# Transformer stack with mLSTM mixer, routed experts, gMLP and attention

A Trainium2 kernel in Tile, and a series of changes to it. Each change is traced through the code, then its result is given.

The kernel keeps a 512-token, 1024-feature activation in `xT`, features on partitions, and runs a mixer, routed experts and later stages over it. `Stream` loads weights into raw tiles by DMA from the sync engine and splits them into high and low float32r parts; `mm3` forms each product as three TensorE matmuls into the PSUM tiles `p0` to `p2`, `q0` and `q1`. Generators in `self.bg` are advanced by `self.step()` once per unit of `group`, so the `mlstm` heads are traced among the projection matmuls. `scales` fills columns 0 to 15 of `self.mod`, and each step of `ada(16, 48)` fills one further column, adding `ada_b` after every eighth. Dependencies follow the order in which instructions are traced, and with `bufs=1` a tile takes its slot once the earlier tile of its tag is released.

## The inputs

The reference program's inputs, by name, type and shape:

~~~text
x: float32 [1, 512, 1024]
c: float32 [1, 1024]
ada_w: float32 [1, 1024, 6144]
ada_b: float32 [1, 6144]
norm1_g: float32 [1, 1024]
w_in: float32 [1, 1024, 2056]
conv_w: float32 [1, 4, 512]
conv_b: float32 [1, 512]
w_q: float32 [1, 4, 128, 128]
w_k: float32 [1, 4, 128, 128]
b_igate: float32 [1, 4]
b_fgate: float32 [1, 4]
mlstm_norm_g: float32 [1, 512]
mlstm_skip: float32 [1, 512]
w_pool: float32 [1, 4, 128, 128]
b_pool: float32 [1, 512]
pool_scale: float32 [1, 512]
w_out: float32 [1, 1024, 1024]
norm2_g: float32 [1, 1024]
w_router_group: float32 [1, 1024, 4]
b_router_group: float32 [1, 4]
w_router_expert: float32 [1, 1024, 32]
b_router_expert: float32 [1, 32]
w_expert_gate: float32 [1, 32, 1024, 512]
w_expert_up: float32 [1, 32, 1024, 512]
w_expert_down: float32 [1, 32, 512, 1024]
final_g: float32 [1024]
a_norm_2: float32 [1, 1024]
a_w_in_2: float32 [1, 1024, 2048]
a_v_norm_2: float32 [1, 1024]
a_w_sp_2: float32 [1, 8, 128, 128]
a_b_sp_2: float32 [1, 8, 128]
a_w_out_2: float32 [1, 1024, 1024]
ffn_norm_2: float32 [2, 1024]
ffn_w_gu_2: float32 [2, 1024, 5632]
ffn_w_down_2: float32 [2, 2816, 1024]
kv_norm_2: float32 [1024]
kv_w_2: float32 [1024, 2048]
b_norm_2: float32 [1, 1024]
b_w_q_2: float32 [1, 1024, 1024]
b_lambda_2: float32 [1, 4, 64]
b_subln_2: float32 [1, 128]
b_w_o_2: float32 [1, 1024, 1024]
final_norm_2: float32 [1024]
~~~

## The kernel

This version passes the check below. Parts that the changes do not touch are left out, as marked.

~~~python
import math
from contextlib import ExitStack
import numpy as np
import concourse.bass as bass
import concourse.bacc as bacc
import concourse.tile as tile
from concourse import mybir
from concourse.bass_utils import run_bass_kernel_spmd
F32 = mybir.dt.float32
F32R = mybir.dt.float32r
I32 = mybir.dt.int32
AF = mybir.ActivationFunctionType
OP = mybir.AluOpType
AX = mybir.AxisListType
S = 512
D = 1024
NT = 4
DT = 8
NH = 4
NE = 32
FF = 2816
EPS = 1e-6
LAM0 = 0.8 - 0.6 * math.exp(-0.3 * 1)
NEG = -1.0e30
BIG = 1 << 20
FSL = (12, 10)
NOVER = 8
def _chunks(w, kts, c0, n=512):
    return np.concatenate([w[k * 128:(k + 1) * 128, c0:c0 + n] for k in kts], axis=1)
def _col(v):
    return np.ascontiguousarray(np.reshape(v, (-1, 128)).T)
COLS = {}
# ... lines 33 to 39 left out
NCOL = _n
SMALL = {}
# ... lines 42 to 45 left out
NSMALL = _n
# ... lines 47 to 74 left out
COFF, CARR = _consts()
def _row_consts():
    pair = np.arange(96, dtype=np.float32)
    thr = 128.0 * (1 + np.arange(96) // 32)
    return np.concatenate([pair, thr, np.arange(1, NOVER + 1)]).astype(np.float32)[None, :]
# ... lines 80 to 83 left out
    def add2(name, arr):
        names.append(("w2", len(w2), name))
        w2.append(arr)
    def add1(name, arr):
        names.append(("w1", len(w1), name))
        w1.append(arr)
# ... lines 90 to 100 left out
    def full(name, w, groups):
        for g in range(groups):
            for h in range(2):
                add2(f"{name}{g}_{h}", _chunks(w, range(4 * h, 4 * h + 4), 512 * g))
# ... lines 105 to 157 left out
class Stream:
    PAIRS = (("w0", "w1"), ("w2", "w3"), ("t0", "t1"), ("t2", "t3"))
    def __init__(self, K, order):
        self.K, self.order = K, order
        self.loaded = self.split = self.next = self.free = 0
        self.raw, self.pair, self.turn, self.rturn = {}, {}, 0, 0
        self.done = set()
        self.ahead, self.npair = 0, 2
        self.stop = self.hold = len(order)
    def fill(self):
        while self.free in self.done:
            self.done.remove(self.free)
            self.free += 1
        while self.loaded < self.stop:
            i = self.loaded
            ap, n, kind, nraw, gain = self.order[i]
            if i >= self.free + nraw:
                break
            self.rturn %= nraw
            t = self.K.sb(f"r{self.rturn}", [128, 2048])
            self.rturn += 1
            self.K.nc.sync.dma_start(t[:, :n], ap)
            self.raw[i] = t
            self.loaded += 1
    def _split(self, i):
        ap, n, kind, _, gain = self.order[i]
        K = self.K
# ... lines 185 to 201 left out
    def get(self):
        i = self.next
        self.next += 1
        self.run(i)
        return self.pair.pop(i)
    def run(self, i=-1):
        while self.split < len(self.order):
            j, kind = self.split, self.order[self.split][2]
            if j > i and (j >= self.loaded or j >= self.hold or len(self.pair) > (self.ahead if kind == "expert" else min(self.ahead, 1)) - (i < 0)):
                break
            self._split(j)
            self.split += 1
            self.fill()
        self.fill()
class Kern:
    def __init__(self, ctx, tc, ap, where):
        self.tc, self.nc, self.ap, self.where = tc, tc.nc, ap, where
        self.pool = ctx.enter_context(tc.tile_pool(name="sb", bufs=1))
        self.pp = ctx.enter_context(tc.tile_pool(name="ps", bufs=1, space=bass.MemoryType.PSUM))
        self.dr = ctx.enter_context(tc.tile_pool(name="dr", bufs=1, space=bass.MemoryType.DRAM))
# ... lines 222 to 226 left out
    def sb(self, tag, shape, dtype=F32, bufs=1):
        self.uid += 1
        return self.pool.tile(shape, dtype, name=f"{tag}_{self.uid}", tag=tag, bufs=bufs)
    def ps(self, i):
        self.uid += 1
        return self.pp.tile([128, 2, 512], F32, name=f"p{i}_{self.uid}", tag=f"p{i}", bufs=1)
    def bank(self, i):
        self.uid += 1
        return self.pp.tile([128, 512], F32, name=f"q{i}_{self.uid}", tag=f"q{i}", bufs=1)
    def banks4(self, i=None):
        if i is None:
            i = self.half
        self.half = 1 - i
        if i == 0:
            a, b = self.ps(0), self.ps(1)
            return [a[:, 0], a[:, 1], b[:, 0], b[:, 1]]
        a = self.ps(2)
        return [a[:, 0], a[:, 1], self.bank(0), self.bank(1)]
    def mm(self, out, l, r, start, stop):
        self.nc.tensor.matmul(out, lhsT=l, rhs=r, start=start, stop=stop)
    def mm3(self, out, l, r, start, stop):
        (lh, ll), (rh, rl) = l, r
        self.mm(out, lh, rh, start, False)
        self.mm(out, lh, rl, False, False)
        self.mm(out, ll, rh, False, stop)
    def act(self, out, in_, f=AF.Copy, **kw):
        return self.nc.scalar.activation(out, in_, f, **kw)
    def tt(self, out, a, b, op):
        return self.nc.vector.tensor_tensor(out=out, in0=a, in1=b, op=op)
    def ts(self, out, a, s1, s2=None, op0=OP.mult, op1=None):
        if s2 is None:
            return self.nc.vector.tensor_scalar(out, a, s1, None, op0=op0)
        return self.nc.vector.tensor_scalar(out, a, s1, s2, op0=op0, op1=op1)
    def stt(self, out, a, s, b, op0, op1, **kw):
        return self.nc.vector.scalar_tensor_tensor(out, a, s, b, op0=op0, op1=op1, **kw)
    def tpairs(self):
        r = []
        for i in range(4):
            t = self.sb(f"t{i}", [128, 2, 2, S], F32R)
            r += [(t[:, 0, 0], t[:, 0, 1]), (t[:, 1, 0], t[:, 1, 1])]
        return r
    def slot(self, i, shape, dtype=F32):
        return self.sb(f"a{i}", shape, dtype)
    def bc(self, ap, o, n):
        return bass.AP(tensor=ap.tensor, offset=ap.offset + o, ap=[[0, 128], [1, n]])
    def const(self, name):
        o, n = COFF[name]
        return self.cst[:, o:o + n]
    def col(self, name, i=0, n=1):
        o = COLS[name] + i
        return self.cols[:, o:o + n]
    def small_w(self, name, o, n):
        o += SMALL[name]
        return self.small[:, o:o + n]
# ... lines 281 to 291 left out
    def bcast_cols(self, out, cols, n):
        for i in range(n):
            self.nc.tensor.transpose(out[:, i * 128:(i + 1) * 128], cols[:, i:i + 1].to_broadcast([128, 128]),
                                     self.const("ident"))
    def stats_add(self, x, dt, tag="sqacc", scale=1.0):
        if dt == 0:
            self.sq[tag] = self.sb(tag, [128, S])
            self.act(self.sq[tag], x, AF.Square, scale=scale)
        else:
            t = self.sb("sqt", [128, S], bufs=2)
            self.act(t, x, AF.Square, scale=scale)
            self.tt(self.sq[tag], self.sq[tag], t, OP.add)
    def sums(self, out, tag="sqacc"):
        for t in range(NT):
            self.mm(out[:, t:t + 1], self.sq[tag][:, t * 128:(t + 1) * 128], self.const("ones")[:, :1], True, True)
    def rstd(self, bank, tag="sqacc"):
        self.sums(bank, tag)
        ms = self.sb("ms", [128, NT])
        self.ts(ms, bank[:, :NT], 1.0 / D, EPS, OP.mult, OP.add)
        return self.rsqrt(ms, NT, "rs")
    def spread(self, bank, y):
        self.bcast_cols(bank, y, NT)
        r = self.sb("rstdB", [128, S])
        self.act(r, bank)
        return r
    def stats_done(self, bank, rcol=None):
        y = self.rstd(bank)
        if rcol is not None:
            self.nc.vector.tensor_copy(rcol, y)
        return self.spread(bank, y)
# ... lines 322 to 332 left out
    def split_scaled(self, hi, lo, x, g):
        self.act(hi, x, AF.Copy, scale=g)
        self.stt(lo, x, g, hi, OP.mult, OP.subtract)
    def split(self, hi, lo, x):
        self.act(hi, x)
        self.tt(lo, x, hi, OP.subtract)
    def step(self):
        for g in list(self.bg):
            try:
                next(g)
            except StopIteration:
                self.bg.remove(g)
    def drain(self):
        while self.bg:
            self.step()
    def group(self, specs, acts, banks, weights_stationary=True, start=True, stop=True):
        for ci, kts in enumerate(specs):
            wh, wl = self.ws.get()
            units = [(i, o) for i in range(len(kts)) for o in range(4)]
            if ci == len(specs) - 1 and stop:
                units = [(i, o) for o in range(4) for i in range(len(kts))]
            for i, o in units:
                kt = kts[i]
                st = start and ci == 0 and i == 0
                sp = stop and ci == len(specs) - 1 and i == len(kts) - 1
                if weights_stationary:
                    c = slice(i * 512 + o * 128, i * 512 + o * 128 + 128)
                    self.mm3(banks[o], (wh[:, c], wl[:, c]), acts[kt], st, sp)
                else:
                    c, r = slice(o * 128, o * 128 + 128), slice(i * 512, i * 512 + 512)
                    self.mm3(banks[o], (acts[kt][0][:, c], acts[kt][1][:, c]), (wh[:, r], wl[:, r]), st, sp)
                self.step()
    def order(self):
        o = []
        def w(name, nraw=4, gain=None):
            k, i = self.where[name]
            o.append((self.ap[k][i], 2048 if k == "w2" else 1024, "split", nraw, gain))
# ... lines 370 to 387 left out
        def full(name, gs, gain=None):
            for g in gs:
                for h in range(2):
                    w(f"{name}{g}_{h}", 2, None if gain is None else (gain, 4 * h))
# ... lines 392 to 440 left out
    def ada_buf(self, k):
        return self.ada_t[k % 4 // 2][:, k % 2]
    def ada_fill(self, most=48):
        done, k = self.ada_n
        while k < min(most, 48, done + 4):
            self.nc.sync.dma_start(self.ada_buf(k), self.ap["w_ada"][k])
            k += 1
        self.ada_n[1] = k
    def load_late(self):
        self.nc.sync.dma_start(self.cst[:, 256:], self.ap["consts"][:, 256:])
        self.nc.sync.dma_start(self.small, self.ap["small"])
    def tmp(self):
        return self.sb("ht", [128, S], bufs=2)
    def mixer(self):
        nc = self.nc
        xT = self.xT
        for dt in range(DT):
            self.stats_add(xT[:, dt], dt)
        self.crow = self.sb("E", [128, D], bufs=2)
        b = self.ps(0)
        for i in range(2):
            self.mm(b[:, i], self.const("ones")[0:1, :], self.c1[:, i * 512:(i + 1) * 512], True, True)
        nc.vector.tensor_copy(self.crow, b.rearrange("p a b -> p (a b)"))
        A1 = self.sb("A1", [128, 8])
        def scales(j):
            self.modulation(self.mod[:, j:j + 1])
            self.modulation(self.mod[:, 8 + j:9 + j])
            m = self.mod[:, j:j + 9:8]
            self.tt(m, m, self.cols[:, COLS["ada_b"] + j:COLS["ada_b"] + j + 9:8], OP.add)
            self.stt(A1[:, j:j + 1], self.mod[:, j:j + 1], 1.0, self.col("norm1_g", j), OP.add, OP.mult)
        y = self.rstd(self.bank(0))
        scales(0)
# ... lines 473 to 475 left out
        for j in range(DT):
            if j < 2:
                self.tt(xr[j], xT[:, j], rB, OP.mult)
            else:
                nc.gpsimd.tensor_tensor(out=xr[j], in0=xT[:, j], in1=rB, op=OP.mult)
        hl = self.tpairs()
        banks = self.banks4(0) + self.banks4(1)
        def operand(j):
            kw = dict(scale=A1[:, j:j + 1], bias=self.mod[:, 8 + j:9 + j])
            t = self.tmp()
            self.act(hl[j][0], xr[j], AF.Identity, **kw)
            self.act(t, xr[j], AF.Identity, **kw)
            return t
        w = self.ws.get()
        t = operand(0)
        self.tt(hl[0][1], t, hl[0][0], OP.subtract)
        scales(1)
        t = operand(1)
        for j in range(DT):
            wh, wl = w
            if j < 6:
                scales(j + 2)
            if j < 7:
                w = self.ws.get()
                self.tt(hl[j + 1][1], t, hl[j + 1][0], OP.subtract)
            if j < 6:
                t = operand(j + 2)
            if j == 3:
                self.load_late()
            if j == 7:
                self.ws.ahead = 1
                self.ws.run()
            for o in (4, 5, 6, 7, 0, 1, 2, 3):
                c = slice(o * 128, o * 128 + 128) if o < 4 else slice(512, 548) if o == 4 else slice(548 + (o - 5) * 128, 676 + (o - 5) * 128)
                out = banks[o][:36] if o == 4 else banks[o]
                self.mm3(out, (wh[:, c], wl[:, c]), hl[j], j == 0, j == 7)
        gs = self.sb("gs", [36, S])
        self.act(gs, banks[4][:36])
        pr = [self.slot(10 + i, [128, 2, S]) for i in range(2)]
        praw, pw = [pr[0][:, 0], pr[0][:, 1], pr[1][:, 0]], pr[1][:, 1]
        for g in range(3):
            self.act(praw[g], banks[5 + g])
        vtt = [self.slot(4 + i, [128, 2, 2, 257]) for i in range(2)]
        vT = [vtt[t // 2][:, t % 2] for t in range(NT)]
        for t in vtt:
            nc.vector.memset(t[:, :, :, 128:129], 1.0)
        uct = [self.slot(i, [128, 2, S]) for i in range(2)]
        uc = [uct[h // 2][:, h % 2] for h in range(NH)]
        plt = [self.slot(2 + i, [128, 2, S]) for i in range(2)]
        pooled = [plt[g // 2][:, g % 2] for g in range(4)]
        ct = {}
        def tap(o):
            ct[o] = self.tmp()
            self.act(ct[o], banks[o], AF.Identity, scale=self.col("conv_w", 12 + o), bias=self.col("conv_b", o))
        def taps(o):
            t = ct[o]
            for k in (2, 1, 0):
                d = 3 - k
                self.stt(t[:, d:], banks[o][:, :S - d], self.col("conv_w", 4 * k + o), t[:, d:], OP.mult, OP.add)
        def silu(o):
            self.act(uc[o], ct[o], AF.Silu)
        def pool(g, raw):
            P = nc.gpsimd
            src = raw
            for k in range(g + 1):
                dst = pw if (g - k) % 2 == 0 else pooled[g]
                d = 1 << k
                P.tensor_tensor(out=dst[:, d:], in0=src[:, d:], in1=src[:, :S - d], op=OP.add)
                P.tensor_copy(dst[:, :d], src[:, :d])
                src = dst
            ic = COFF["invc"][0] + 16 * g
            out = pooled[g]
            P.tensor_scalar(out[:, 16:], src[:, 16:], 1.0 / (2 << g), None, op0=OP.mult)
            P.tensor_tensor(out=out[:, :16], in0=src[:, :16], in1=self.cst[:, ic:ic + 16], op=OP.mult)
            P.tensor_tensor(out=out, in0=out, in1=raw, op=OP.subtract)
        def side():
            g = self.gate_rows(gs)
            tap(0)
            next(g)
            taps(0)
            tap(1)
            next(g)
            taps(1)
            next(g)
            silu(0)
            silu(1)
            tap(2)
            tap(3)
            for _ in g:
                pass
            for _ in range(17):
                yield
            taps(2)
            taps(3)
            silu(2)
            silu(3)
            for g in range(3):
                pool(g, praw[g])
        self.bg.append(side())
        vb = self.banks4(1)
        self.group(self.HALVES, hl, vb, weights_stationary=False)
        for t in range(NT):
            v = vb[t].rearrange("p (a b e) -> p a b e", a=2, b=2)
            for i in range(2):
                self.act(vT[t][:, :, 129 * i:129 * i + 128], v[:, :, i])
        wh, wl = self.ws.get()
        p3 = self.ps(0)[:, 0]
        for k in range(8):
            c = slice(k * 128, k * 128 + 128)
            self.mm3(p3, (wh[:, c], wl[:, c]), hl[k], k == 0, k == 7)
        self.act(praw[0], p3)
        pool(3, praw[0])
        self.gate_cols()
        qk = []
        for h in range(NH):
            b = self.ps((h + 1) % 2)
            self.mm(b[:, 0], self.small_w("w_q", h * 128, 128), uc[h], True, True)
            self.mm(b[:, 1], self.small_w("w_k", h * 128, 128), uc[h], True, True)
            t = self.slot(6 + h, [128, 2, S])
            self.act(t[:, 0], b[:, 0], AF.Copy, scale=128.0 ** -0.5)
            self.act(t[:, 1], b[:, 1])
            qk.append((t[:, 0], t[:, 1]))
        bp = self.sb("bp", [128, 4])
        self.tt(bp, self.col("b_pool", 0, 4), self.col("pool_scale", 0, 4), OP.mult)
        def pool_out(g):
            b = self.ps(g % 2)[:, 0]
            self.mm(b, self.small_w("w_pool", g * 128, 128), pooled[g], True, True)
            self.act(pooled[g], b, AF.Identity, scale=self.col("pool_scale", g), bias=bp[:, g:g + 1])
        for g in range(3):
            pool_out(g)
        ada = self.ada(16, 48)
        yl = [None] * 8
        so = []
        self.pooled_done = False
        self.bg.append(self.mlstm(qk, vT, uc, so, yl, ada))
        ob = self.banks4(0)
        self.group(self.HALVES, hl, ob)
        sot = self.slot(10, [128, 2, S])
        so += [sot[:, 0], sot[:, 1], self.small_w("w_q", 0, S), self.small_w("w_k", 0, S)]
        for o in range(4):
            self.act(so[o], ob[o], AF.Sigmoid)
        for i in (2, 3):
            t = self.sb(f"t{i}", [128, 2, 2, S], F32R)
            yl[2 * i], yl[2 * i + 1] = (t[:, 0, 0], t[:, 0, 1]), (t[:, 1, 0], t[:, 1, 1])
        pool_out(3)
        for g in range(4):
            self.split(*yl[4 + g], pooled[g])
            self.step()
        self.pooled_done = True
        for g in range(2):
            bk = self.banks4(0)
            self.group(([4, 5, 6, 7],), yl, bk)
            for o in range(4):
                d = 4 * g + o
                self.stt(xT[:, d], bk[o], self.mod[:, 16 + d:17 + d], xT[:, d], OP.mult, OP.add)
        self.drain()
        self.G2 = self.sb("G2", [128, 8])
        self.stt(self.G2, self.mod[:, 24:32], 1.0, self.col("norm2_g", 0, 8), OP.add, OP.mult)
        self.h2t = [self.slot(i, [128, 2, S]) for i in range(4)]
        h2 = [self.h2t[dt // 2][:, dt % 2] for dt in range(DT)]
        def logits(dt):
            self.mm(self.lT[:36], self.small_w("w_r", dt * 36, 36), h2[dt], dt == 0, dt == 7)
        def shift():
            while self.ada_n[0] < 40:
                next(ada)
                yield
            self.lT = self.ps(0)[:, 0]
            sb = self.ps(1)
            for dt in range(DT):
                self.mm(sb[:, 0, :36], self.mod[:, 32 + dt:33 + dt].to_broadcast([128, 128]), self.small_w("w_r", dt * 36, 36), dt == 0, dt == 7)
            self.tt(self.rbias, self.rbias, sb[:, 0, :36], OP.add)
            yield
            shb = self.ps(1)
            for dt in range(DT):
                nc.tensor.transpose(shb[:, dt // 4, (dt % 4) * 128:(dt % 4) * 128 + 128], self.mod[:, 32 + dt:33 + dt].to_broadcast([128, 128]),
                                    self.const("ident"))
            self.shift = self.slot(8, [128, D])
            self.act(self.shift, shb.rearrange("p a b -> p (a b)"))
            yield
            for dt in range(4):
                logits(dt)
                yield
        for g in range(2):
            bk = self.banks4(g)
            if g == 1:
                self.bg.append(shift())
            self.group(([0, 1, 2, 3],), yl, bk)
            self.drain()
            for o in range(4):
                d = 4 * g + o
                self.stt(xT[:, d], bk[o], self.mod[:, 16 + d:17 + d], xT[:, d], OP.mult, OP.add)
                self.act(h2[d], xT[:, d], AF.Copy, scale=self.G2[:, d:d + 1])
                self.stats_add(xT[:, d], d)
                if g == 1:
                    logits(d)
        self.ada_gf = ada
        self.ws.ahead, self.ws.npair = 3, 4
    def modulation(self, out):
        t = self.ada_buf(self.ada_n[0])
        self.stt(t, t, 1.0, self.crow, OP.mult, OP.mult, accum_out=out)
        self.ada_n[0] += 1
        self.ada_fill()
    def ada(self, c0, c1):
        for c in range(c0, c1):
            self.modulation(self.mod[:, c:c + 1])
            if c % 8 == 7:
                m = self.mod[:, c - 7:c + 1]
                self.tt(m, m, self.col("ada_b", c - 7, 8), OP.add)
            yield
    def gate_rows(self, gs):
        nc = self.nc
        t = self.sb("E", [4, 2, S], bufs=2)
        fg, a = t[:, 0], t[:, 1]
        b, c = self.sb("W", [4, S], bufs=2), self.sb("W", [4, S], bufs=2)
        ig = gs[0:4]
        self.ts(ig, ig, self.gb[:, 0:1], None, OP.add)
        self.act(a, gs[32:36])
        self.ts(fg, a, self.gb[:, 1:2], None, OP.add)
        self.act(a, fg, AF.Abs)
        self.act(a, a, AF.Exp, scale=-1.0)
        yield
        self.ts(b, a, 1.0, None, OP.add)
        self.act(c, b, AF.Ln)
        yield
        self.stt(a, b, -1.0, a, OP.add, OP.subtract)
        self.act(b, c, AF.Exp, scale=-1.0)
        yield
        self.tt(a, a, b, OP.mult)
# ... lines 704 to 712 left out
        self.tt(fg, b, a, OP.subtract)
        self.td = self.sb("totd", [4, NH, NT])
        self.tt(self.td, self.const("ident")[:4, :4].unsqueeze(2).to_broadcast([4, NH, NT]),
                b[:, 127::128].unsqueeze(1).to_broadcast([4, NH, NT]), OP.mult)
    def gate_cols(self):
        nc = self.nc
        tr = self.bank(1)
        for t in range(NT):
            s = slice(t * 128, t * 128 + 128)
            nc.tensor.transpose(tr[:, 4 * t:4 * t + 4], self.gi[:, s], self.const("ident")[:4, :4])
            nc.tensor.transpose(tr[:, 16 + 4 * t:20 + 4 * t], self.gm[:, s], self.const("ident")[:4, :4])
        self.mm(tr[:, 32:48], self.const("ones")[:4, :], self.td.rearrange("p h c -> p (h c)"), True, True)
        g = self.sb("gcols", [128, 48])
        self.act(g, tr[:, :48])
        self.colx = self.sb("colx", [128, NT, NT, NH])
        tot = g[:, 32:48].rearrange("p (h c) -> p c h", h=NH)
        for j in range(NT):
            nc.vector.tensor_copy(self.colx[:, j, j], g[:, 4 * j:4 * j + 4])
            for c in range(j + 1, NT):
                self.tt(self.colx[:, j, c], self.colx[:, j, c - 1], tot[:, c - 1], OP.add)
        self.em = self.sb("em", [128, 16])
        self.act(self.em, g[:, 16:32], AF.Exp, scale=-1.0)
    def mlstm(self, qk, vT, uc, so, yl, ada):
        nc = self.nc
        num = [None] * NH
        Pa, Pb = self.slot(11, [128, 2, S]), self.sb("gs", [128, 256])
        P = [Pa[:, 0], Pa[:, 1, :384], Pb, Pa[:, 1, 384:]]
        sq = self.sb("msq", [128, NH, NT])
        dn = self.sb("mdn", [128, NH, NT])
        scl = self.sb("mscl", [128, NH, NT])
        def scores(h, j, bm):
            n = S - 128 * j
            sp = self.bank((j + 1) % 2)
            self.mm(sp[:, :n], qk[h][1][:, j * 128:(j + 1) * 128], qk[h][0][:, j * 128:], True, True)
            W = self.sb("W", [128, S], bufs=2)
            self.stt(W[:, :128], bm[:, j * 128:(j + 1) * 128], self.colx[:, j, j, h:h + 1], self.const("mneg"), OP.add, OP.add)
            self.act(W[:, :128], W[:, :128], AF.Exp)
            for c in range(j + 1, NT):
                self.act(W[:, (c - j) * 128:(c - j + 1) * 128], bm[:, c * 128:(c + 1) * 128], AF.Exp,
                         bias=self.colx[:, j, c, h:h + 1])
            self.tt(P[j], sp[:, :n], W[:, :n], OP.mult)
        def values(h, t, pv):
            a, i = h // 2, h % 2
            for j in range(t + 1):
                self.mm(pv[:, t // 2, (t % 2) * 256:(t % 2) * 256 + 129], P[j][:, (t - j) * 128:(t - j + 1) * 128],
                        vT[j][:, a, 128 * i:128 * i + 129], j == 0, j == t)
        def moments(h, pv):
            i = h % 2
            v = pv.rearrange("p a (b e) -> p a b e", b=2)
            num[h] = self.slot(6 + h, [128, NT, 128])
            self.act(num[h].rearrange("p (a b) e -> p a b e", a=2), v[:, :, :, i:i + 128])
            nc.vector.tensor_copy(dn[:, h].rearrange("p (a b) -> p a b", a=2), v[:, :, :, 128 * (1 - i)])
            for t in range(NT):
                junk = self.sb("sqt", [128, S], bufs=2)
                self.act(junk[:, :128], num[h][:, t], AF.Square, accum_out=sq[:, h, t:t + 1])
        def scales(h0):
            s = slice(h0, h0 + 2)
            f = lambda x: x[:, s].rearrange("p h t -> p (h t)")
            r, t = self.sb("mr", [128, 2, NT]), self.sb("mt", [128, 2, NT])
            self.stt(r, dn[:, s], -1.0, dn[:, s], OP.mult, OP.max)
            self.tt(r, r, self.em.rearrange("p (t h) -> p h t", h=NH)[:, s], OP.max)
            nc.vector.reciprocal(r, r)
            self.stt(t, sq[:, s], 1.0 / 128, r, OP.mult, OP.mult)
            self.tt(t, t, r, OP.mult)
            self.ts(t, t, EPS, None, OP.add)
            y = self.rsqrt(t.rearrange("p h t -> p (h t)"), 8, "mrs")
            self.tt(scl[:, s], y.rearrange("p (h t) -> p h t", h=2), r, OP.mult)
        def output(h):
            if h == 0:
                for i in range(2):
                    t = self.sb(f"t{i}", [128, 2, 2, S], F32R)
                    yl[2 * i], yl[2 * i + 1] = (t[:, 0, 0], t[:, 0, 1]), (t[:, 1, 0], t[:, 1, 1])
            for t in range(NT):
                self.act(num[h][:, t], num[h][:, t], AF.Copy, scale=scl[:, h, t:t + 1])
            b = self.bank(h % 2)
            for t in range(NT):
                nc.tensor.transpose(b[:, t * 128:(t + 1) * 128], num[h][:, t], self.const("ident"))
            t1 = self.tmp()
            nc.gpsimd.tensor_scalar(uc[h], uc[h], self.col("mlstm_skip", h), None, op0=OP.mult)
            self.stt(t1, b, self.col("mlstm_norm_g", h), uc[h], OP.mult, OP.add)
            self.tt(t1, t1, so[h], OP.mult)
            self.split(*yl[h], t1)
        for h in range(NH):
            bm0 = self.bank(0)
            self.mm(bm0, self.const("ident")[:4, h:h + 1].to_broadcast([4, 128]), self.bm, True, True)
            bm = self.sb("sqt", [128, S], bufs=2)
            self.act(bm, bm0)
            yield
            for j in range(NT):
                scores(h, j, bm)
                yield
            if h == 2:
                scales(0)
            next(ada)
            yield
            next(ada)
            yield
            pv = self.ps(2)
            for t in range(NT):
                values(h, t, pv)
                if t > 0:
                    next(ada)
                    yield
            moments(h, pv)
            yield
        scales(2)
        yield
        for h in range(NH):
            while not self.pooled_done:
                yield
            output(h)
            next(ada)
            yield
    def route(self):
        nc = self.nc
        h2 = [self.h2t[dt // 2][:, dt % 2] for dt in range(DT)]
        rs = self.rstd(self.bank(0))
        lT = self.sb("gs", [36, S])
        self.act(lT, self.lT[:36])
        lb = self.bank(1)
        for t in range(NT):
            nc.tensor.transpose(lb[:, t * 36:t * 36 + 36], lT[:, t * 128:(t + 1) * 128], self.const("ident")[:36, :36])
        self.h2d = self.dr.tile([S, D], F32, name="h2d")
        for t in range(NT):
            bk = self.ps((1, 2, 0)[t % 3])
            for dt in range(DT):
                nc.tensor.transpose(bk[:, dt // 4, (dt % 4) * 128:(dt % 4) * 128 + 128], h2[dt][:, t * 128:(t + 1) * 128],
                                    self.const("ident"))
            ht = self.slot(4 + t, [128, D])
            self.act(ht, bk.rearrange("p a b -> p (a b)"), AF.Copy, scale=rs[:, t:t + 1])
            nc.gpsimd.tensor_tensor(out=ht, in0=ht, in1=self.shift, op=OP.add)
            nc.sync.dma_start(self.h2d[t * 128:(t + 1) * 128], ht)
        self.xg = [self.slot(i, [128, D]) for i in range(3)]
        for x in self.xg:
            nc.gpsimd.memset(x, 0.0)
        L = self.sb("L", [128, NT, 36])
        self.tt(L, lb[:, :144].rearrange("p (t e) -> p t e", t=NT), rs.unsqueeze(2).to_broadcast([128, NT, 36]), OP.mult)
        self.tt(L, L, self.rbias.unsqueeze(1).to_broadcast([128, NT, 36]), OP.add)
        def first_max(v, n, w, tag):
# ... lines 852 to 869 left out
        A = self.slot(10, [128, 3, NT, 4, 8])
# ... lines 871 to 874 left out
        rk = self.bank(0)
        self.mm(rk[:, :128], self.const("lower"), Af[:, 2].rearrange("p t e -> p (t e)"), True, False)
        for u in range(3):
            self.mm(rk[:, u * 32 + 32:128], self.const("ones"), Af[:, 2, u].unsqueeze(1).to_broadcast([128, 3 - u, 32]), False, u == 2)
        pay = self.slot(11, [128, 2, NT, 32])
        po = COFF["pay"][0]
# ... lines 881 to 887 left out
        def table(blk):
# ... lines 889 to 895 left out
            for i in range(8):
                self.mm(tab[:, blk * 32:blk * 32 + 32], oh[:, i], pay[:, i // NT, i % NT], i == 0, i == 7)
        def indices(w0, w1):
            n = w1 - w0
# ... lines 900 to 909 left out
        def later():
# ... lines 911 to 926 left out
            for t in range(NT):
                self.mm(tab[:, 128:160], self.const("ones"), Af[:, 2, t], t == 0, t == NT - 1)
            cnt = self.sb("cnt", [1, 32])
            self.act(cnt, tab[0:1, 128:160])
# ... lines 931 to 939 left out
            self.tt(pf, pf, fl, OP.mult)
            lst = self.slot(10, [1, NOVER, 96])
            self.tt(lst, pf.unsqueeze(1).to_broadcast([1, NOVER, 96]),
                    self.rc[:, 192:192 + NOVER].unsqueeze(2).to_broadcast([1, NOVER, 96]), OP.is_equal)
            self.tt(lst, lst, self.rc[:, 0:96].unsqueeze(1).to_broadcast([1, NOVER, 96]), OP.mult)
            pr, ex = novf[:, 1:1 + NOVER], novf[:, 1 + NOVER:]
            nc.vector.tensor_reduce(pr, lst, AX.X, OP.add)
            self.ts(ex, pr, 32.0, -32.0, OP.is_ge, OP.mult)
            self.tt(ex, ex, pr, OP.add)
            w = self.sb("exw", [1, NOVER])
            self.ts(w, pr, 64.0, -32.0, OP.is_ge, OP.mult)
            self.tt(ex, ex, w, OP.add)
            self.over = self.sb("overi", [1, 1 + 2 * NOVER], I32)
            nc.vector.tensor_copy(self.over, novf)
        self.route_later = later
    def gather(self, e):
        self.nc.gpsimd.indirect_dma_start(out=self.xg[e % 3], out_offset=None, in_=self.h2d[:, :],
                                          in_offset=bass.IndirectOffsetOnAxis(ap=self.gidx[:, e:e + 1], axis=0),
                                          bounds_check=S - 1, oob_is_err=False)
    def scatter(self, y, idx):
        self.nc.gpsimd.indirect_dma_start(out=self.y2[:, :], out_offset=bass.IndirectOffsetOnAxis(ap=idx, axis=0),
                                          in_=y, in_offset=None, bounds_check=2 * S - 1, oob_is_err=False)
    def experts(self):
        nc = self.nc
        self.y2 = self.dr.tile([2 * S, D], F32, name="y2")
        for e in range(2):
            self.gather(e)
        for _ in self.ada_gf:
            pass
        self.ws.stop = self.ws.hold = len(self.ws.order)
        self.ws.run()
        XT, ACT = {}, {}
        def x_t(e):
            b = self.ps(1)
            x = self.xg[e % 3]
            for k in range(8):
                nc.tensor.transpose(b[:, k // 4, (k % 4) * 128:(k % 4) * 128 + 128], x[:, k * 128:(k + 1) * 128], self.const("ident"))
            th = self.slot(3 + 2 * (e % 2), [128, D], F32R)
            tl = self.slot(4 + 2 * (e % 2), [128, D], F32R)
            f = b.rearrange("p a b -> p (a b)")
            self.act(th, f)
            self.tt(tl, f, th, OP.subtract)
            XT[e] = (th, tl)
        def gu(e, h, banks):
            th, tl = XT[e]
            for g in range(2):
                wh, wl = self.ws.get()
                for i in range(4):
                    k = 4 * h + i
                    c, r = slice(k * 128, k * 128 + 128), slice(i * 512, i * 512 + 512)
                    self.mm3(banks[:, g], (th[:, c], tl[:, c]), (wh[:, r], wl[:, r]), k == 0, k == 7)
        def act_t(e):
            b = self.bank(0)
            a = ACT[e]
            for k in range(4):
                nc.tensor.transpose(b[:, k * 128:k * 128 + 128], a[:, k * 128:(k + 1) * 128], self.const("ident"))
            t = self.slot(7 + e % 2, [128, 2, 512], F32R)
# ... lines 997 to 999 left out
        def down(e):
            t = ACT.pop(e)
            b = self.ps(2)
            for g in range(2):
                wh, wl = self.ws.get()
                for k in range(4):
                    c, r = slice(k * 128, k * 128 + 128), slice(k * 512, k * 512 + 512)
                    self.mm3(b[:, g], (t[:, 0, c], t[:, 1, c]), (wh[:, r], wl[:, r]), k == 0, k == 3)
            yo = self.slot(9 + e % 2, [128, D])
            self.act(yo, b.rearrange("p a b -> p (a b)"))
# ... lines 1010 to 1012 left out
        for e in range(NE + 1):
            if e < NE:
                banks = self.ps(0)
                gu(e, 0, banks)
            if e > 0:
# ... lines 1018 to 1030 left out
    def overflow(self):
        nc, tc = self.nc, self.tc
        _, (n,) = nc.values_load_multi_w_load_instructions(self.over[0:1, 0:1], min_val=0, max_val=NOVER)
        with tc.For_i(0, n, 1) as i:
# ... lines 1035 to 1045 left out
            nc.gpsimd.indirect_dma_start(out=x, out_offset=None, in_=self.h2d[:, :],
                                         in_offset=bass.IndirectOffsetOnAxis(ap=gi[:, 0:1], axis=0),
                                         bounds_check=S - 1, oob_is_err=False)
            b = self.ps(1)
            for k in range(8):
                nc.tensor.transpose(b[:, k // 4, (k % 4) * 128:(k % 4) * 128 + 128], x[:, k * 128:(k + 1) * 128], self.const("ident"))
            xt = self.slot(1, [128, D])
            self.act(xt, b.rearrange("p a b -> p (a b)"))
            def weights(c):
                w = self.sb(f"t{c % 2}", [128, 2048])
                nc.sync.dma_start(w, self.ap["we"][bass.ds(e * 6 + c, 1)].rearrange("o p c -> (o p) c"))
                return w
            gub = self.ps(0)
            for c in range(4):
                w = weights(c)
                for k in range(4):
                    kk = 4 * (c // 2) + k
                    self.mm(gub[:, c % 2], xt[:, kk * 128:kk * 128 + 128], w[:, k * 512:(k + 1) * 512], kk == 0, kk == 7)
            sg = self.slot(11, [128, 2, 512])
            self.act(sg[:, 0], gub[:, 0], AF.Silu)
# ... lines 1066 to 1070 left out
            self.act(at, b)
            yb = self.ps(2)
            for g in range(2):
                w = weights(4 + g)
                for k in range(4):
                    self.mm(yb[:, g], at[:, k * 128:k * 128 + 128], w[:, k * 512:(k + 1) * 512], k == 0, k == 3)
            yo = self.slot(9, [128, D])
            self.act(yo, yb.rearrange("p a b -> p (a b)"))
            self.scatter(yo, si[:, 0:1])
    def combine(self):
        nc = self.nc
        xT = self.xT
        ya = [[self.slot(2 * t + k, [128, D]) for k in range(2)] for t in range(NT)]
        for t in range(NT):
            for k in range(2):
                nc.gpsimd.dma_start(ya[t][k], self.y2[k * S + t * 128:k * S + (t + 1) * 128])
        fa = self.sb("fa", [128, 8])
        self.tt(fa, self.col("final_g", 0, 8), self.col("a_norm_2", 0, 8), OP.mult)
        for t in range(NT):
            self.act(ya[t][0], ya[t][0], AF.Copy, scale=self.g1[:, t:t + 1])
            self.stt(ya[t][0], ya[t][1], self.g2[:, t:t + 1], ya[t][0], OP.mult, OP.add)
        hl = self.tpairs()
        for i in range(4):
            b = self.ps(i % 3)
            for dt in (2 * i, 2 * i + 1):
                for t in range(NT):
# ... lines 1097 to 1100 left out
    HALVES = ([0, 1, 2, 3], [4, 5, 6, 7])
    def gmlp(self, hl):
        nc = self.nc
        xT = self.xT
# ... lines 1105 to 1128 left out
        def residual():
            r = self.spread(self.ps(2)[:, 0], f["r1"])
            for dt in range(DT):
                self.stt(xT[:, dt], xT[:, dt], self.col("final_g", dt), r, OP.mult, OP.mult)
# ... lines 1133 to 1174 left out
        return self.residual_stage(self.HALVES, zl, lambda d: self.col("ffn_norm_2", d))
    def residual_stage(self, specs, acts, gain=None, last=True, plain=False):
        hl = self.tpairs() if gain is not None or plain else None
        for g in range(2):
# ... lines 1179 to 1192 left out
        return hl
    def ffn(self, l, hl, gain=None, plain=False):
        f = {}
        self.factor(f)
# ... lines 1197 to 1215 left out
        return nxt
    def attention(self, hl):
        nc = self.nc
        lam = self.sb("gs", [1, 384])
# ... lines 1220 to 1277 left out
    def heads(self, qT, kT, v, nlam, sg, ol):
# ... lines 1279 to 1282 left out
        def scores(h, t, Lh):
# ... lines 1284 to 1288 left out
            E = self.sb("E", [128, 2, S], bufs=2)
# ... lines 1290 to 1301 left out
        def turn(h, t, E):
            n = (t + 1) * 128
            tp = self.bank(0)
            for j in range(t + 1):
                nc.tensor.transpose(tp[:, j * 128:(j + 1) * 128], E[:, 0, j * 128:(j + 1) * 128], self.const("ident"))
            self.act(aTb[h % 2][:, 0:t + 1, t * 128:(t + 1) * 128], tp[:, :n].rearrange("p (j t) -> p j t", t=128))
        def values(h):
            av = self.bank(1)
            for j in range(NT):
                self.mm(av[:, j * 128:], v[j][:, h * 128:(h + 1) * 128], aTb[h % 2][:, j, j * 128:], j == 0, j == NT - 1)
            t = self.sb("sqt", [128, S], bufs=2)
            self.act(t, av, AF.Square)
            self.act(oT[:, h % 3], av)
            return t
        def squares(h, t):
            b = self.bank(1)
            for j in range(NT):
                self.mm(b[:, j:j + 1], t[:, j * 128:(j + 1) * 128], self.const("ones")[:, :1], True, True)
            self.ts(ssq[:, h % 2], b[:, :NT], 1.0 / 128, EPS, OP.mult, OP.add)
# ... lines 1321 to 1344 left out
        for h in range(8):
# ... lines 1346 to 1349 left out
            for t in range(NT):
                E = scores(h, t, Lh)
# ... lines 1352 to 1370 left out
NRAW, AHEAD = 4, (1, 3)
def build(nc, ap, where, dbg=None):
    with tile.TileContext(nc) as tc, ExitStack() as ctx:
        K = Kern(ctx, tc, ap, where)
# ... lines 1375 to 1386 left out
def program(arrs, where, dbg=()):
    nc = bacc.Bacc("TRN2", target_bir_lowering=False, num_devices=1)
    ap = {}
    for n, v in arrs.items():
        ap[n] = nc.dram_tensor(f"in_{n}", v.shape, mybir.dt.from_np(v.dtype), kind="ExternalInput").ap()
    ap["out"] = nc.dram_tensor("out_0_dram", (DT, 128, S), F32, kind="ExternalOutput").ap()
    build(nc, ap, where, {n: nc.dram_tensor("dbg_" + n, s, F32, kind="ExternalOutput").ap() for n, s in dbg})
    return nc
def kernel(**inputs):
    arrs, where = layout({k: np.asarray(v) for k, v in inputs.items()})
    nc = program(arrs, where)
    r = run_bass_kernel_spmd(nc, [{f"in_{n}": v for n, v in arrs.items()}], core_ids=[0])
    out = r.results[0]["out_0_dram"]
    return np.ascontiguousarray(out.reshape(D, S).T).reshape(1, S, D)
~~~

## The check

Each version is built for the chip and then run in the instruction-level simulator with its race detector on. The run must end, and the outputs must be finite and agree with the reference within bounds. A version can fail by a data race (a PSUM bank conflict among them), a semaphore race, a deadlock, NaN or inf, wrong values, a read of memory that it has not written, or a refusal by the build. The simulator fills memory that was never written with NaN and refuses most reads of bytes that still belong to an earlier tile. Tile gives a tile its slot at its first write; tiles of one tag take their slots in the order in which the code first writes them, while other ready work may be reordered; a deadlock over slots is found when the kernel is built.

## Change 1, to the kernel above

~~~diff
--- before.py
+++ after.py
@@ -579,30 +579,33 @@
             for i in range(2):
                 self.act(vT[t][:, :, 129 * i:129 * i + 128], v[:, :, i])
         wh, wl = self.ws.get()
-        p3 = self.ps(0)[:, 0]
+        b = self.ps(0)
         for k in range(8):
             c = slice(k * 128, k * 128 + 128)
-            self.mm3(p3, (wh[:, c], wl[:, c]), hl[k], k == 0, k == 7)
-        self.act(praw[0], p3)
+            self.mm3(b[:, 0], (wh[:, c], wl[:, c]), hl[k], k == 0, k == 7)
+        self.act(praw[0], b[:, 0])
         pool(3, praw[0])
-        self.gate_cols()
+        bp = self.sb("bp", [128, 4])
+        self.tt(bp, self.col("b_pool", 0, 4), self.col("pool_scale", 0, 4), OP.mult)
+        def pool_out(g, b):
+            self.mm(b, self.small_w("w_pool", g * 128, 128), pooled[g], True, True)
+            self.act(pooled[g], b, AF.Identity, scale=self.col("pool_scale", g), bias=bp[:, g:g + 1])
         qk = []
-        for h in range(NH):
-            b = self.ps((h + 1) % 2)
+        def query_key(h, b):
             self.mm(b[:, 0], self.small_w("w_q", h * 128, 128), uc[h], True, True)
             self.mm(b[:, 1], self.small_w("w_k", h * 128, 128), uc[h], True, True)
             t = self.slot(6 + h, [128, 2, S])
             self.act(t[:, 0], b[:, 0], AF.Copy, scale=128.0 ** -0.5)
             self.act(t[:, 1], b[:, 1])
             qk.append((t[:, 0], t[:, 1]))
-        bp = self.sb("bp", [128, 4])
-        self.tt(bp, self.col("b_pool", 0, 4), self.col("pool_scale", 0, 4), OP.mult)
-        def pool_out(g):
-            b = self.ps(g % 2)[:, 0]
-            self.mm(b, self.small_w("w_pool", g * 128, 128), pooled[g], True, True)
-            self.act(pooled[g], b, AF.Identity, scale=self.col("pool_scale", g), bias=bp[:, g:g + 1])
-        for g in range(3):
-            pool_out(g)
+        pool_out(0, b[:, 1])
+        query_key(0, self.ps(2))
+        pool_out(1, self.bank(0))
+        self.gate_cols()
+        query_key(1, self.ps(1))
+        pool_out(2, self.bank(0))
+        query_key(2, self.ps(2))
+        query_key(3, self.ps(0))
         ada = self.ada(16, 48)
         yl = [None] * 8
         so = []
@@ -617,7 +620,7 @@
         for i in (2, 3):
             t = self.sb(f"t{i}", [128, 2, 2, S], F32R)
             yl[2 * i], yl[2 * i + 1] = (t[:, 0, 0], t[:, 0, 1]), (t[:, 1, 0], t[:, 1, 1])
-        pool_out(3)
+        pool_out(3, self.ps(0)[:, 0])
         for g in range(4):
             self.split(*yl[4 + g], pooled[g])
             self.step()
@@ -636,9 +639,6 @@
         def logits(dt):
             self.mm(self.lT[:36], self.small_w("w_r", dt * 36, 36), h2[dt], dt == 0, dt == 7)
         def shift():
-            while self.ada_n[0] < 40:
-                next(ada)
-                yield
             self.lT = self.ps(0)[:, 0]
             sb = self.ps(1)
             for dt in range(DT):
@@ -655,21 +655,36 @@
             for dt in range(4):
                 logits(dt)
                 yield
+        def rest():
+            for _ in ada:
+                yield
+                yield
+        def late_shift():
+            for _ in range(7):
+                yield
+            yield from shift()
+        while self.ada_n[0] < 32:
+            next(ada)
+        self.bg.append(rest())
         for g in range(2):
             bk = self.banks4(g)
             if g == 1:
-                self.bg.append(shift())
+                while self.ada_n[0] < 40:
+                    next(ada)
+                self.bg.append(late_shift())
             self.group(([0, 1, 2, 3],), yl, bk)
-            self.drain()
+            if g == 1:
+                self.drain()
             for o in range(4):
                 d = 4 * g + o
                 self.stt(xT[:, d], bk[o], self.mod[:, 16 + d:17 + d], xT[:, d], OP.mult, OP.add)
+                self.stats_add(xT[:, d], d)
                 self.act(h2[d], xT[:, d], AF.Copy, scale=self.G2[:, d:d + 1])
-                self.stats_add(xT[:, d], d)
                 if g == 1:
                     logits(d)
-        self.ada_gf = ada
         self.ws.ahead, self.ws.npair = 3, 4
+        self.ws.stop = len(self.ws.order)
+        self.ws.fill()
     def modulation(self, out):
         t = self.ada_buf(self.ada_n[0])
         self.stt(t, t, 1.0, self.crow, OP.mult, OP.mult, accum_out=out)
@@ -792,6 +807,7 @@
             self.stt(t1, b, self.col("mlstm_norm_g", h), uc[h], OP.mult, OP.add)
             self.tt(t1, t1, so[h], OP.mult)
             self.split(*yl[h], t1)
+        left = [0, 1]
         for h in range(NH):
             bm0 = self.bank(0)
             self.mm(bm0, self.const("ident")[:4, h:h + 1].to_broadcast([4, 128]), self.bm, True, True)
@@ -803,7 +819,10 @@
                 yield
             if h == 2:
                 scales(0)
-            next(ada)
+            if h == 3 and self.pooled_done:
+                output(left.pop(0))
+            else:
+                next(ada)
             yield
             next(ada)
             yield
@@ -811,17 +830,18 @@
             for t in range(NT):
                 values(h, t, pv)
                 if t > 0:
-                    next(ada)
+                    if h == 3 and self.pooled_done and t == 2:
+                        output(left.pop(0))
+                    elif t < 3:
+                        next(ada)
                     yield
             moments(h, pv)
             yield
         scales(2)
-        yield
-        for h in range(NH):
-            while not self.pooled_done:
-                yield
+        while not self.pooled_done:
+            yield
+        for h in left + [2, 3]:
             output(h)
-            next(ada)
             yield
     def route(self):
         nc = self.nc
@@ -964,9 +984,7 @@
         self.y2 = self.dr.tile([2 * S, D], F32, name="y2")
         for e in range(2):
             self.gather(e)
-        for _ in self.ada_gf:
-            pass
-        self.ws.stop = self.ws.hold = len(self.ws.order)
+        self.ws.hold = len(self.ws.order)
         self.ws.run()
         XT, ACT = {}, {}
         def x_t(e):
~~~

The change reassigns PSUM tiles for the pool, query and key products, issues `output(0)` and `output(1)` within the last `mlstm` head, and spreads the remaining `ada` steps over later groups. Two things are to be checked: whether `output` runs once per head after `scl` and `so` are written, and whether `self.mod[:, 24:32]` is complete, `ada_b` included, when `self.G2` is computed.

Each head of `mlstm` has 11 yields, so heads 0 to 2 take 33 steps. The `ob` group makes 32 calls of `self.step()` and the four splits make four, so 36 steps precede `self.pooled_done = True`. The test `if h == 3 and self.pooled_done:` falls in step 39 and the one with `t == 2` in step 42, so `output(0)` and `output(1)` are popped once each. `left + [2, 3]` then issues heads 2 and 3. `scales(0)` ran in head 2, `scales(2)` precedes that loop, and `so` is filled before the flag. This place holds.

Heads 0 to 2 call `next(ada)` four times each, since `elif t < 3:` skips t = 3, and head 3 calls it twice. These 14 steps write columns 16 to 29. After `self.drain()`, the `self.G2` instruction reads `self.mod[:, 24:32]`, while steps c = 30 and 31 come from `while self.ada_n[0] < 32:`, traced further down. Columns 30 and 31 are read unwritten. Columns 24 to 29 also lack `ada_b`, added in step c = 31, but the read stops first on the unwritten bytes.

Verdict: it reads memory that it has not written, or goes out of bounds.

Result: the version read memory that it had not written, or went out of bounds.

~~~text
RuntimeError: Attempt to read data for sbuf tensor mod_13_93 (id: 18) accessed memory that's partially uninitialized
~~~

## Change 2, to the kernel above

~~~diff
--- before.py
+++ after.py
@@ -792,6 +792,7 @@
             self.stt(t1, b, self.col("mlstm_norm_g", h), uc[h], OP.mult, OP.add)
             self.tt(t1, t1, so[h], OP.mult)
             self.split(*yl[h], t1)
+        left = [0, 1]
         for h in range(NH):
             bm0 = self.bank(0)
             self.mm(bm0, self.const("ident")[:4, h:h + 1].to_broadcast([4, 128]), self.bm, True, True)
@@ -803,7 +804,10 @@
                 yield
             if h == 2:
                 scales(0)
-            next(ada)
+            if h == 3 and self.pooled_done:
+                output(left.pop(0))
+            else:
+                next(ada)
             yield
             next(ada)
             yield
~~~

The change adds a list `left` to `mlstm` and, in the last head once `pooled_done` is set, calls `output(left.pop(0))` in place of one `next(ada)`. Two things are to be checked: whether `output(h)`, which updates `num[h]` and `uc[h]` in place, runs exactly once for each head, and whether `scl`, `so` and the slots `t0` and `t1` are ready at the new call.

Each head of `mlstm` has 11 yields: one after `bm`, four in `scores`, two around `next(ada)`, three in `values`, one after `moments`. The new test in head 3 therefore runs in step 39. The `ob` group gives 32 steps and the four splits four more, after which `self.pooled_done` is set, so at step 39 the flag is true and `output(0)` is issued. The final loop still reads `for h in range(NH):` and does not consult `left`, so `output(0)` is issued again.

`output` works in place. `num[0]` is multiplied by `scl[:, 0, t:t + 1]` twice and `uc[0]` by `mlstm_skip` twice. The second call also replaces `yl[0]`, and the group over `[0, 1, 2, 3]` multiplies that squared-factor result into `xT`.

At the early call `scales(0)` has run in head 2, `so` is filled, and the `ob` group, the last reader of `hl` in `t0` and `t1`, is already traced. Readiness holds; the two calls run in traced order, so the damage is purely numerical: head 0 is wrong in every token.

Verdict: it gives wrong values.

Result: the version gave wrong values.

~~~text
output 0 (1, 512, 1024): relative error 3.594e-01 (under 2e-2 is asked for); farthest at (0, 3, 304): 3.702160596847534 for -1.241150140762329
~~~

## Change 3, to the kernel above

~~~diff
--- before.py
+++ after.py
@@ -579,30 +579,33 @@
             for i in range(2):
                 self.act(vT[t][:, :, 129 * i:129 * i + 128], v[:, :, i])
         wh, wl = self.ws.get()
-        p3 = self.ps(0)[:, 0]
+        b = self.ps(0)
         for k in range(8):
             c = slice(k * 128, k * 128 + 128)
-            self.mm3(p3, (wh[:, c], wl[:, c]), hl[k], k == 0, k == 7)
-        self.act(praw[0], p3)
+            self.mm3(b[:, 0], (wh[:, c], wl[:, c]), hl[k], k == 0, k == 7)
+        self.act(praw[0], b[:, 0])
         pool(3, praw[0])
-        self.gate_cols()
+        bp = self.sb("bp", [128, 4])
+        self.tt(bp, self.col("b_pool", 0, 4), self.col("pool_scale", 0, 4), OP.mult)
+        def pool_out(g, b):
+            self.mm(b, self.small_w("w_pool", g * 128, 128), pooled[g], True, True)
+            self.act(pooled[g], b, AF.Identity, scale=self.col("pool_scale", g), bias=bp[:, g:g + 1])
         qk = []
-        for h in range(NH):
-            b = self.ps((h + 1) % 2)
+        def query_key(h, b):
             self.mm(b[:, 0], self.small_w("w_q", h * 128, 128), uc[h], True, True)
             self.mm(b[:, 1], self.small_w("w_k", h * 128, 128), uc[h], True, True)
             t = self.slot(6 + h, [128, 2, S])
             self.act(t[:, 0], b[:, 0], AF.Copy, scale=128.0 ** -0.5)
             self.act(t[:, 1], b[:, 1])
             qk.append((t[:, 0], t[:, 1]))
-        bp = self.sb("bp", [128, 4])
-        self.tt(bp, self.col("b_pool", 0, 4), self.col("pool_scale", 0, 4), OP.mult)
-        def pool_out(g):
-            b = self.ps(g % 2)[:, 0]
-            self.mm(b, self.small_w("w_pool", g * 128, 128), pooled[g], True, True)
-            self.act(pooled[g], b, AF.Identity, scale=self.col("pool_scale", g), bias=bp[:, g:g + 1])
-        for g in range(3):
-            pool_out(g)
+        pool_out(0, b[:, 1])
+        query_key(0, self.ps(2))
+        pool_out(1, self.bank(0))
+        self.gate_cols()
+        query_key(1, self.ps(1))
+        pool_out(2, self.bank(0))
+        query_key(2, self.ps(2))
+        query_key(3, self.ps(0))
         ada = self.ada(16, 48)
         yl = [None] * 8
         so = []
@@ -617,7 +620,7 @@
         for i in (2, 3):
             t = self.sb(f"t{i}", [128, 2, 2, S], F32R)
             yl[2 * i], yl[2 * i + 1] = (t[:, 0, 0], t[:, 0, 1]), (t[:, 1, 0], t[:, 1, 1])
-        pool_out(3)
+        pool_out(3, self.ps(0)[:, 0])
         for g in range(4):
             self.split(*yl[4 + g], pooled[g])
             self.step()
@@ -629,6 +632,8 @@
                 d = 4 * g + o
                 self.stt(xT[:, d], bk[o], self.mod[:, 16 + d:17 + d], xT[:, d], OP.mult, OP.add)
         self.drain()
+        while self.ada_n[0] < 32:
+            next(ada)
         self.G2 = self.sb("G2", [128, 8])
         self.stt(self.G2, self.mod[:, 24:32], 1.0, self.col("norm2_g", 0, 8), OP.add, OP.mult)
         self.h2t = [self.slot(i, [128, 2, S]) for i in range(4)]
@@ -636,9 +641,6 @@
         def logits(dt):
             self.mm(self.lT[:36], self.small_w("w_r", dt * 36, 36), h2[dt], dt == 0, dt == 7)
         def shift():
-            while self.ada_n[0] < 40:
-                next(ada)
-                yield
             self.lT = self.ps(0)[:, 0]
             sb = self.ps(1)
             for dt in range(DT):
@@ -655,21 +657,34 @@
             for dt in range(4):
                 logits(dt)
                 yield
+        def rest():
+            for _ in ada:
+                yield
+                yield
+        def late_shift():
+            for _ in range(7):
+                yield
+            yield from shift()
+        self.bg.append(rest())
         for g in range(2):
             bk = self.banks4(g)
             if g == 1:
-                self.bg.append(shift())
+                while self.ada_n[0] < 40:
+                    next(ada)
+                self.bg.append(late_shift())
             self.group(([0, 1, 2, 3],), yl, bk)
-            self.drain()
+            if g == 1:
+                self.drain()
             for o in range(4):
                 d = 4 * g + o
                 self.stt(xT[:, d], bk[o], self.mod[:, 16 + d:17 + d], xT[:, d], OP.mult, OP.add)
+                self.stats_add(xT[:, d], d)
                 self.act(h2[d], xT[:, d], AF.Copy, scale=self.G2[:, d:d + 1])
-                self.stats_add(xT[:, d], d)
                 if g == 1:
                     logits(d)
-        self.ada_gf = ada
         self.ws.ahead, self.ws.npair = 3, 4
+        self.ws.stop = len(self.ws.order)
+        self.ws.fill()
     def modulation(self, out):
         t = self.ada_buf(self.ada_n[0])
         self.stt(t, t, 1.0, self.crow, OP.mult, OP.mult, accum_out=out)
@@ -792,6 +807,7 @@
             self.stt(t1, b, self.col("mlstm_norm_g", h), uc[h], OP.mult, OP.add)
             self.tt(t1, t1, so[h], OP.mult)
             self.split(*yl[h], t1)
+        left = [0, 1]
         for h in range(NH):
             bm0 = self.bank(0)
             self.mm(bm0, self.const("ident")[:4, h:h + 1].to_broadcast([4, 128]), self.bm, True, True)
@@ -803,7 +819,10 @@
                 yield
             if h == 2:
                 scales(0)
-            next(ada)
+            if h == 3 and self.pooled_done:
+                output(left.pop(0))
+            else:
+                next(ada)
             yield
             next(ada)
             yield
@@ -811,17 +830,18 @@
             for t in range(NT):
                 values(h, t, pv)
                 if t > 0:
-                    next(ada)
+                    if h == 3 and self.pooled_done and t == 2:
+                        output(left.pop(0))
+                    elif t < 3:
+                        next(ada)
                     yield
             moments(h, pv)
             yield
         scales(2)
-        yield
-        for h in range(NH):
-            while not self.pooled_done:
-                yield
+        while not self.pooled_done:
+            yield
+        for h in left + [2, 3]:
             output(h)
-            next(ada)
             yield
     def route(self):
         nc = self.nc
@@ -964,9 +984,7 @@
         self.y2 = self.dr.tile([2 * S, D], F32, name="y2")
         for e in range(2):
             self.gather(e)
-        for _ in self.ada_gf:
-            pass
-        self.ws.stop = self.ws.hold = len(self.ws.order)
+        self.ws.hold = len(self.ws.order)
         self.ws.run()
         XT, ACT = {}, {}
         def x_t(e):
~~~

The change reassigns PSUM tiles for the pool, query and key products, issues two `output` calls within the last `mlstm` head, advances `ada` to 32 before `self.G2`, and finishes `ada` inside `mixer`. Two things are to be checked: whether `self.mod` columns are complete before `self.G2` and `shift` read them, and whether all `ada_buf` reads are issued before `self.ws.fill()` loads further raw tiles.

Heads 0 to 2 make four `next(ada)` calls each. Head 3 reaches its tests at steps 39 and 42, after the 36 steps that precede `self.pooled_done = True`, so it makes two and issues `output(0)` and `output(1)`; `left + [2, 3]` issues the other two. That is 14 steps, c = 16 to 29. `while self.ada_n[0] < 32:` adds c = 30 and 31, and the latter adds `ada_b` to columns 24 to 31 before `self.G2` reads them. `rest()` advances `ada` on every second step, so the 16 steps of group g = 0 write c = 32 to 39 with their bias. `late_shift()` is appended afterwards and enters `shift` at step 8 of group g = 1.

In group g = 1, `rest()` takes c = 40 to 47 on steps 1, 3, up to 15. The `self.drain()` under `if g == 1:` then exhausts it, so all 32 steps are traced. `self.ws.fill()` stands below that loop, so every `ada_buf` read is traced before its loads, and `if i >= self.free + nraw:` still bounds how far those loads run ahead of the splits. Each reassigned PSUM tile is copied out by `self.act` before the code uses its tag again, and `scales(0)` and `so` precede the early `output` calls.

Verdict: it passes the check.

Result: the version passed the check.
